# A change to a kernel

A Trainium2 kernel in raw Bass. Each change is traced through the code before it is run; then its result is given, and at the end why.

## The inputs

From the reference program:

~~~python
D_MODEL = 1024
BATCH = 1
SEQ = 256
DEPTH = 1
HEAD_DIM = 64
NSA_HEADS = 8
NSA_GROUPS = 2
NSA_REP = NSA_HEADS // NSA_GROUPS
CMP_BLOCK = 32
CMP_STRIDE = 16
CMP_HIDDEN = 256
SEL_BLOCK = 64
SEL_TOPK = 16
NSA_WINDOW = 512
NSA_QBLOCK = 128
SWA_HEADS = 8
SWA_KV_HEADS = 2
SWA_REP = SWA_HEADS // SWA_KV_HEADS
SWA_WINDOW = 128
SWA_QBLOCK = 128
D_FF = 4 * D_MODEL
NUM_BUCKETS = 32
MAX_DISTANCE = 1024
N_BIAS_HEADS = NSA_HEADS + SWA_HEADS
RMS_EPS = 1e-6
NSA_Q_DIM = NSA_HEADS * HEAD_DIM
NSA_KV_DIM = NSA_GROUPS * HEAD_DIM
SWA_Q_DIM = SWA_HEADS * HEAD_DIM
SWA_KV_DIM = SWA_KV_HEADS * HEAD_DIM
IN_SIZES = (NSA_Q_DIM,) + (NSA_KV_DIM,) * 6 + (3 * NSA_HEADS, SWA_Q_DIM, SWA_KV_DIM, SWA_KV_DIM, D_MODEL, D_MODEL)
IN_DIM = int(sum(IN_SIZES))
IN_OFFSETS = tuple(int(o) for o in np.cumsum(IN_SIZES)[:-1])
DEPTH_2 = 2
N_A_LAYERS = DEPTH_2 // 2
N_B_LAYERS = DEPTH_2 - N_A_LAYERS
POOL_WINDOWS = (2, 4, 8, 16)
N_POOL_GROUPS = len(POOL_WINDOWS)
HEAD_DIM_2 = 128
def setup_inputs(seed=0):
    out = dict(first_inputs(seed))
    for name, value in second_inputs(seed + 1).items():
        if name != "x":
            out[name + "_2"] = value
    return out
def setup_inputs(seed=0):
    import zlib
    import numpy as np
    out = dict(_drawn_inputs(seed))
    spreads = {}
    factors = {'attn_sinks': 6.858, 'kv_norm_2': 4.908, 'k_norm_2': 8.0, 'q_norm_2': 8.0}
    for name, (base, spread) in spreads.items():
        noise = np.random.default_rng([zlib.crc32(name.encode()), seed]).standard_normal(out[name].shape)
        drawn = base * np.exp(spread * noise) if base else spread * noise
        out[name] = jnp.asarray(drawn.astype(out[name].dtype))
    for name, factor in factors.items():
        out[name] = (out[name] * factor).astype(out[name].dtype)
    return out
~~~

## The kernel

This version passes the check below. Parts that the changes do not touch are left out, as marked.

~~~python
from contextlib import ExitStack
import math
import numpy as np
import concourse.bass as bass
from concourse import mybir
F32 = mybir.dt.float32
F32R = mybir.dt.float32r
ALU = mybir.AluOpType
ACT = mybir.ActivationFunctionType
AX = mybir.AxisListType
P = 128
T = 256
D = 1024
KT = D // P
HD = 64
# ... lines 16 to 19 left out
SLOT = 2048
NEG = -1.0e30
FLOOR = -1.0e29
EPS = 1e-6
# ... lines 24 to 30 stand in the diff
N_SLOTS = 0
for _n, _w in STAGES:
    START[_n] = N_SLOTS
# ... lines 34 to 49 left out
TWO_LOADS |= {START[name] + at for name in ("ffn0", "ffn1", "ffn2", "ffn3") for at, key in enumerate(FFN_ORDER)
              if key[0] == "g"}
def filled(n):
    return sum(32 if m in TWO_LOADS else 16 for m in range(n % 3, n + 1, 3))
PAIR_MODS = [(0, 1), (2, 3), (4, 5), (6, 7), (18, 19), (8, 17), (9, 10), (11, 12), (13, 14), (15, 16)]
# ... lines 55 to 63 stand in the diff
    JOBS_AT[START["out"] + _m] = (next(_jobs),)
# ... lines 65 to 71 stand in the diff
PIECES_AT = {}
PAIR_SUMMED = {}
def _piece(mod, half, b, col):
    first = mod[0] if half in ("sum", "turn") else mod
    pair = next(p for p, mods in enumerate(PAIR_MODS) if first in mods)
# ... lines 77 to 84 stand in the diff
                        (("ffn0", 5), (((6, 7), "turn", 7, 0),)),
                        ((3, 0), (((18, 19), "sum", 7, 0),)),
                        ((3, 1), (((18, 19), "turn", 7, 0),)),
# ... lines 88 to 113 left out
for _n, _w in (("ident", 128), ("ones", 128), ("causal", 256), ("cmpmask", 32),
               ("cos", 256), ("sin", 256)):
# ... lines 116 to 160 left out
def build(nc, A, cst_dram, onehot_dram, dmask_dram, band_dram, bias_dram, out):
    with ExitStack() as ctx:
        def sb(name, shape, dt=F32):
            return ctx.enter_context(nc.sbuf_tensor(name, shape, dt))
        def sem(name):
            return ctx.enter_context(nc.semaphore(name))
# ... lines 167 to 169 left out
        whi = sb("whi", [P, 3, SLOT], F32R)
        wlo = sb("wlo", [P, 3, SLOT], F32R)
        ada = sb("ada", [P, 2, SLOT])
        acc = sb("acc", [P, 3, SLOT])
        xt = sb("xt", [P, 2, D])
        full = sb("full", [P, KT, T])
        uhi = sb("uhi", [P, KT, T], F32R)
        ulo = sb("ulo", [P, KT, T], F32R)
        wide = sb("wide", [P, 4096])
        arena = sb("arena", [P, 5504])
        mix = sb("mix", [P, 2048])
        hsplit = sb("hsplit", [P, 2048], F32R)
# ... lines 182 to 185 left out
        mods = sb("mods", [P, NMOD, KT])
        scal = sb("scal", [P, 8, KT])
        st = sb("st", [P, 2, 8])
        csilu = sb("csilu", [P, KT])
# ... lines 190 to 196 stand in the diff
        bank = [ctx.enter_context(nc.psum_tensor(f"bank{i}", [P, 512], F32)) for i in range(8)]
        def const(name):
            return cst[:, CST[name][0]:CST[name][1]]
        ident, ones = const("ident"), const("ones")
        SA = {"ffn0": 0, "ffn1": 2, "kv": 3, "ffn2": 4, "moba": 5, "ffn3": 6}
        def cols(buf, a, *dims):
            n = int(np.prod(dims))
            v = buf[:, a:a + n]
            if len(dims) == 2:
                return v.rearrange("p (a b) -> p a b", a=dims[0])
            if len(dims) == 3:
                return v.rearrange("p (a b c) -> p a b c", a=dims[0], b=dims[1])
            return v
# ... lines 210 to 213 left out
        kT = cols(arena, 2048, 3, T)
        vv = cols(arena, 2816, 3, 2, P)
        kvr = cols(arena, 3584, 2, T)
        kvx = cols(arena, 4096, 2, 2, T)
        vcs = arena[0:16, 5120:5248].rearrange("p (g d) -> p g d", g=2)
# ... lines 219 to 226 stand in the diff
        relb = mix[0:32, 1280:1296]
        bvec = mix[0:16, 1600:1984]
        bias_nsa = cols(acc[:, 2, :], 0, NH, T)
        bias_swa = [cols(arena, 3584, 6, T), cols(cst, CST["cos"][0], 2, T)]
# ... lines 231 to 264 left out
        cst_in = sem("cst_in")
# ... lines 266 to 275 left out
        lo_done = sem("lo_done")
        pe_done = sem("pe_done")
# ... lines 278 to 285 left out
        late_done = sem("late_done")
# ... lines 287 to 289 left out
        u_turned = sem("u_turned")
# ... lines 291 to 294 left out
        u2_hi = sem("u2_hi")
        u2_lo = sem("u2_lo")
# ... lines 297 to 307 stand in the diff
        ckv_done = sem("ckv_done")
        bvec_mm = sem("bvec_mm")
# ... lines 310 to 316 stand in the diff
        mix_pre_done = sem("mix_pre_done")
        cs_mm = sem("cs_mm")
# ... lines 319 to 358 left out
        dve_own = sem("dve_own")
        act_own = sem("act_own")
        block = ctx.enter_context(nc.Block())
        def v8(buf, n):
            return buf[:, ring(n), :].rearrange("p (k c) -> p k c", k=8)
# ... lines 364 to 384 left out
        def late_loads():
            ada_rows = A["ada_b_2"].rearrange("l (r c) -> (l r) c", c=P)
            yield vrows[0:80, 1, :], ada_rows[0:80]
            yield vrows[0:64, 2, :], ada_rows[80:144]
            yield vrows[64:80, 2, :], A["kv_ada_b_2"].rearrange("(r c) -> r c", c=P)
            yield vrows[0:16, 3, :], A["cmp_pos_k"][0].rearrange("(r i) d -> r (i d)", i=2)
            yield vrows[16:32, 3, :], A["cmp_pos_v"][0].rearrange("(r i) d -> r (i d)", i=2)
# ... lines 392 to 398 stand in the diff
        N_CONSTS, N_LATE = len(list(const_loads())), len(list(late_loads()))
        ffn_layer = {"ffn0": (0, 0), "ffn1": (0, 1), "ffn2": (1, 0), "ffn3": (1, 1)}
# ... lines 401 to 409 left out
        G = START["gate"]
# ... lines 411 to 427 left out
        def wait_f(eng, v, t, c):
            if t == 1 and c == 1:
                eng.wait_ge(pe_done, F_END[v])
# ... lines 431 to 433 left out
        def _(sp):
            def slot(n, view, src):
                if before(n):
                    sp.wait_ge(lo_done, before(n))
                sp.dma_start(view(raw, n), src).then_inc(loaded[ring(n)], 16)
                for j in JOBS_AT.get(n, ()):
                    job(j)
            def job(j):
                pair, k = j // KT, j % KT
                rows = slice(k * P, k * P + P)
                if pair == 5:
                    src = A["ada_w_2"][:, rows, 8 * D:9 * D].rearrange("l p c -> p l c")
                elif pair == 4:
                    src = A["kv_ada_w_2"][rows, :].rearrange("p (a c) -> p a c", a=2)
# ... lines 448 to 463 stand in the diff
                else:
# ... lines 465 to 473 stand in the diff
            pair_jobs = PAIR_JOBS
            def up(n):
                s = UP + n
                w = A["w_up_nsa" if n % 2 else "w_up_swa"][0].rearrange("(g t d) c -> g d t c", g=2, d=HD)
                c0 = 512 * (n // 2)
                sp.wait_ge(lo_done, before(s))
                sp.dma_start(v4(raw, s)[0:HD], w[0][:, :, c0:c0 + 512]).then_inc(loaded[ring(s)], 16)
                sp.dma_start(v4(raw, s)[HD:P], w[1][:, :, c0:c0 + 512]).then_inc(loaded[ring(s)], 16)
# ... lines 482 to 503 left out
            def ffn(name):
# ... lines 505 to 507 left out
                for at, (kind, i, q) in enumerate(FFN_ORDER):
# ... lines 509 to 512 left out
                    sp.wait_ge(lo_done, before(n))
# ... lines 514 to 535 left out
            for t in range(2):
                for c in range(2):
                    sp.wait_ge(x_ready, 28 + 2 * t + c + 1)
                    sp.dma_start(out[0, t * P:(t + 1) * P, 512 * c:512 * c + 512],
                                 xt[:, t, 512 * c:512 * c + 512]).then_inc(out_dma, 16)
            sp.wait_ge(out_dma, 64)
        @block.gpsimd
# ... lines 543 to 550 stand in the diff
                           bvec.unsqueeze(1).to_broadcast([16, BIAS_COPIES, 384])).then_inc(bvec_out, 16)
            pool.wait_ge(in_taken, 3)
            for g in range(2):
                src = kvr[g * HD:(g + 1) * HD]
                pool.dma_start(kvx[0:HD, :, g, :], src).then_inc(kvx_in, 16)
                pool.dma_start(kvx[HD:P, :, g, 0:T - 1], src[:, :, 1:T]).then_inc(kvx_in, 16)
# ... lines 557 to 564 left out
            pool.wait_ge(blk_full, 2)
# ... lines 566 to 587 left out
            pool.dma_start(pool_g, A["norm_g_2"][0, 1].partition_broadcast(P)).then_inc(pool_in, 16)
# ... lines 589 to 602 left out
        def _(pe):
            def mm3(o, sh, sl, mh, ml, start, stop, skip=False):
                nc.tensor.matmul(o, sh, mh, start=start, stop=False, skip_group_check=skip)
                nc.tensor.matmul(o, sh, ml, start=False, stop=False, skip_group_check=skip)
                return nc.tensor.matmul(o, sl, mh, start=False, stop=stop, skip_group_check=skip)
            def tokens(t):
                return slice(t * P, (t + 1) * P)
# ... lines 610 to 612 left out
            def partition_sum(r):
                pair, which, mod, half, at, col = PIECES[r]
                pe.wait_ge(ada_used, KT * (pair + 1))
# ... lines 616 to 647 left out
            def turn_u(e, t):
                for c in range(2):
# ... lines 650 to 653 left out
                    ins.then_inc(u_turned, 1)
            def keep_busy(count, o):
                for _ in range(count):
                    nc.tensor.transpose(o[:, 0:P], ident, ident)
            def first_chunk(n, e, o):
                window(e, 0)
                if e == 2:
# ... lines 661 to 666 stand in the diff
                if e in (5, 7):
                    keep_busy(10 if e == 5 else 14, bank[3 if e == 7 else 6])
                for t in range(2):
                    for q in range(2):
                        pe.wait_ge(lo_done, n + q + 1)
# ... lines 672 to 674 left out
                        if t == 1:
                            ins.then_inc(pe_done, 1)
# ... lines 677 to 680 left out
            def u_slot(n, q, o):
                pe.wait_ge(lo_done, n + 1)
                for t in range(2):
                    for k in range(4):
                        ins = u_part(o[t][:], n, 4 * q + k, k, t, q == 0 and k == 0, q == 1 and k == 3)
                ins.then_inc(pe_done, 1)
                piece(n)
# ... lines 688 to 704 left out
            def down_wait(n, p):
                pe.wait_ge(lo_done, n + 1)
# ... lines 707 to 711 left out
            def down(n, p, first=False):
                down_wait(n, p)
                down_half(n, p, 0, first)
                down_half(n, p, 1, first).then_inc(pe_done, 1)
                piece(n)
            def down_last(n, p):
                down_wait(n, p)
                for t in range(2):
                    for c in range(2):
                        down_part(n, p, t, c, False, True).then_inc(pe_done if t and c else f_ready, 1)
                piece(n)
            pe.wait_ge(cst_in, 16)
            keep_busy(20, bank[6])
            pe.wait_ge(mix_pre_in, 16)
            nc.tensor.transpose(bank[7][:, 384:392], vrows[0:8, 0, :], ident[0:8, 0:8]).then_inc(mix_pre_t, 1)
            keep_busy(14, bank[6])
            for c in range(2):
                for t in range(2):
# ... lines 730 to 733 left out
                    ins.then_inc(u_turned, 1)
            pe.wait_ge(consts_in, 16 * (N_CONSTS - 1))
            pe.wait_ge(mix_pre_done, 1)
            nc.tensor.transpose(bank[7][:, 384:384 + NVEC], vrows[0:NVEC, 0, :], ident[0:NVEC, 0:NVEC]).then_inc(vec_t, 1)
            keep_busy(12, bank[6])
            def wide8(n, o, u_at=None):
                pe.wait_ge(lo_done, n + 1)
# ... lines 741 to 746 left out
                ins.then_inc(pe_done, 1)
                piece(n)
            def q_half(n, q, banks):
                pe.wait_ge(lo_done, n + 1)
                wh, wl = v4(whi, n), v4(wlo, n)
# ... lines 752 to 758 left out
                ins.then_inc(pe_done, 1)
            def first_half(q, banks):
                wh, wl = v4(whi, q), v4(wlo, q)
                pe.wait_ge(u_lo, 2 * q + 2)
                for k in range(4):
                    if k == 3:
                        pe.wait_ge(lo_done, q + 1)
                    else:
                        pe.wait_ge(tile_lo, 3 * q + k + 1)
                    for t in range(4):
                        m = slice(t * P, (t + 1) * P)
                        kk = 4 * q + k
# ... lines 771 to 785 stand in the diff
            first_half(1, bank[0:2])
            pe.wait_ge(vec_done, 1)
            pe.wait_ge(late_in, 16 * N_LATE)
            nc.tensor.matmul(bank[7][0:16, 0:384], relb, onehot, start=True, stop=True).then_inc(bvec_mm, 1)
            nc.tensor.transpose(bank[6][:, 128:208], vrows[0:80, 1, :], ident[0:80, 0:80])
            nc.tensor.transpose(bank[6][:, 208:288], vrows[0:80, 2, :], ident[0:80, 0:80])
            nc.tensor.transpose(bank[6][:, 288:320], vrows[0:32, 3, :], ident[0:32, 0:32]).then_inc(late_t, 1)
# ... lines 793 to 831 stand in the diff
                    nc.tensor.matmul(bank[4][g * HD:(g + 1) * HD, 256:256 + NCMP], w2[:, 0, m, :],
                                     h1[:, 0, m, g * NCMP:(g + 1) * NCMP], start=m == 0, stop=m == 1)
# ... lines 834 to 840 left out
            for t in range(4):
                for qt in range(2):
                    c = qt * 64 + t * 16
                    for g in range(2):
                        ins = nc.tensor.matmul(bank[4 + g][:, c:c + NCMP],
                                               qn[g * HD:(g + 1) * HD, t, qt * P:(qt + 1) * P],
                                               kcT[g * HD:(g + 1) * HD, 0:NCMP], start=True, stop=True)
# ... lines 848 to 853 stand in the diff
                    b = [2, 3, 6, 7][h // 2]
# ... lines 855 to 861 stand in the diff
                chunk, k = GATE_PARTS[i, place]
                n = G + 2 * chunk + k // 4
                if k == 0:
                    if chunk == 2:
                        pe.wait_ge(in_taken, 10)
                    else:
                        pe.wait_ge(o_taken, 2)
                if k % 4 == 0:
                    pe.wait_ge(lo_done, n + 1)
                for t in range(2):
                    ins = u_part(bank[(0 if chunk == 2 else 2) + t][:], n, k, k % 4, t, k == 0, k == 7)
                if k % 4 == 3:
                    ins.then_inc(pe_done, 1)
# ... lines 875 to 927 left out
            def first_values(i):
# ... lines 929 to 931 left out
                if 2 * i == NH:
                    pe.wait_ge(in_taken, 11)
# ... lines 934 to 961 left out
            for n in range(4):
                pe.wait_ge(lo_done, UP + n + 1)
                pe.wait_ge(o_lo, 2 if n == 0 else 4)
                if n == 2:
                    pe.wait_ge(in_taken, 12)
# ... lines 967 to 971 left out
                ins.then_inc(pe_done, 1)
# ... lines 973 to 980 left out
            for q in range(4):
                n = START["out"] + q
                pe.wait_ge(lo_done, n + 1)
# ... lines 984 to 1119 left out
            def q_slot(n, o, heads=()):
# ... lines 1121 to 1128 left out
                ins.then_inc(pe_done, 1)
# ... lines 1130 to 1148 left out
            for q in range(4):
                n = START["wo"] + q
                pe.wait_ge(lo_done, n + 1)
# ... lines 1152 to 1157 left out
                ins.then_inc(pe_done, 1)
            ffn("ffn3", 7)
        @block.scalar
        def _(act):
            own = [0]
            def link(ins):
                own[0] += 1
                ins.then_inc(act_own, 1)
                act.wait_ge(act_own, own[0])
            def conv(n):
                if n >= N_SLOTS:
                    return
                act.wait_ge(loaded[ring(n)], filled(n))
                if before(n):
                    act.wait_ge(pe_done, before(n))
                if n in QUERY_SLOTS:
                    for g in range(2):
                        ins = nc.scalar.activation(paired(whi, n, g), grouped(raw, n, g), ACT.Copy)
                else:
                    ins = nc.scalar.activation(whi[:, ring(n), :], raw[:, ring(n), :], ACT.Copy)
                ins.then_inc(hi_done, 1)
            def conv_tiles(n):
                act.wait_ge(loaded[ring(n)], filled(n))
                for k in range(4):
                    nc.scalar.activation(paired_tile(whi, n, k), grouped_tile(raw, n, k),
                                         ACT.Copy).then_inc(hi_done if k == 3 else tile_hi, 1)
# ... lines 1184 to 1211 left out
            def u_high(e, t):
                for c in range(2):
                    act.wait_ge(u_full, 4 * turned(e) + 2 * t + c + 1)
                    s = slice(4 * c, 4 * c + 4)
                    nc.scalar.activation(uhi[:, s, t * P:(t + 1) * P], full[:, s, t * P:(t + 1) * P],
                                         ACT.Copy).then_inc(u_hi, 1)
            def turn(v, n, normed=False, silu=False):
# ... lines 1219 to 1243 left out
            def first_high(c):
                for t in range(2):
                    act.wait_ge(u_full, 2 * c + t + 1)
                    s = slice(4 * c, 4 * c + 4)
                    nc.scalar.activation(uhi[:, s, t * P:(t + 1) * P], full[:, s, t * P:(t + 1) * P],
                                         ACT.Copy).then_inc(u_hi, 1)
            first_high(0)
            conv_tiles(0)
            first_high(1)
            conv_tiles(1)
# ... lines 1254 to 1262 stand in the diff
                    ins = nc.scalar.activation(qn[:, 2 * n:2 * n + 2, :], o[:], ACT.Copy, scale=HD ** -0.5)
                elif n in (3, 4):
# ... lines 1265 to 1273 stand in the diff
                if n in (1, 4):
                    take_in(n - 1)
# ... lines 1276 to 1287 stand in the diff
                    ins = nc.scalar.activation(gates[:, t, 512 * chunk:512 * chunk + 512],
# ... lines 1289 to 1302 stand in the diff
            conv(G + 3)
            take_gates(0)
            conv(G + 4)
# ... lines 1306 to 1309 left out
            for q in range(4):
                nc.scalar.activation(pcT[:, 2 * q:2 * q + 2, :], bank[[2, 3, 6, 7][q]][0:NCMP, :],
                                     ACT.Copy).then_inc(cs_done, 1)
            def o_high(dst, src):
                nc.scalar.activation(dst, src, ACT.Copy).then_inc(o_hi, 1)
# ... lines 1315 to 1326 left out
            def first_copies(i):
                for u in (2 * i, 2 * i + 1):
# ... lines 1329 to 1331 left out
                    nc.scalar.activation(prob1T[u % 2], bank[6 + u % 2][:, 0:384], ACT.Copy).then_inc(s_copied, 1)
            for i in range(NP + 2):
# ... lines 1334 to 1343 left out
                if i == 6:
                    act.wait_ge(s_pv, NH)
                    for q in range(2):
                        nc.scalar.activation(o_swa[:, 2 * q:2 * q + 2, :], bank[2 + q][:], ACT.Copy).then_inc(o_taken, 1)
# ... lines 1348 to 1351 left out
                if i in (11, 12):
                    q = i - 11
                    act.wait_ge(o_taken, 2)
                    act.wait_ge(pe_done, G + 7)
# ... lines 1356 to 1361 left out
            for c in (2, 0, 3, 1):
                act.wait_ge(in_taken, 9 + c)
# ... lines 1364 to 1369 left out
            def y_high(c):
                for q in (2 * c, 2 * c + 1):
                    act.wait_ge(y_turned, q + 1)
                    nc.scalar.activation(uhi[:, 2 * q:2 * q + 2, :], bank[4 + q][:], ACT.Copy).then_inc(y_hi, 1)
            act.wait_ge(pe_done, UP + 3)
# ... lines 1375 to 1377 left out
            act.wait_ge(pe_done, UP + 4)
# ... lines 1379 to 1383 left out
            def h_high(p):
                act.wait_ge(h_turned, p + 1)
                if p >= 2:
                    act.wait_ge(pe_done, PIECE_SLOT[p - 2] + 1)
                nc.scalar.activation(hb(p)[0], bank[6][:], ACT.Copy).then_inc(h_hi, 1)
            def take_hidden(i):
                act.wait_ge(pe_done, START["mlp"] + MLP_AT["g", i, 1] + 1)
# ... lines 1391 to 1406 left out
            def ffn(name):
                b, p0, c0 = START[name], PIECE0[name], CHUNK0[name]
                for at, (kind, i, q) in enumerate(FFN_ORDER[:-2]):
                    if (kind, q) == ("g", 0) and i > 0:
                        h_high(p0 + i - 1)
                    if (kind, q) == ("g", 1):
                        act.wait_ge(pe_done, b + at + 1)
# ... lines 1414 to 1422 left out
            for t in range(2):
# ... lines 1424 to 1429 left out
                for c in range(2):
                    act.wait_ge(u_turned, 12 + 2 * t + c + 1)
# ... lines 1432 to 1565 left out
        def _(dve):
            own = [0]
            def link(ins):
                own[0] += 1
                ins.then_inc(dve_own, 1)
                dve.wait_ge(dve_own, own[0])
# ... lines 1572 to 1583 left out
            def conv(n):
                if n >= N_SLOTS:
                    return
                dve.wait_ge(hi_done, n + 1)
                if n in QUERY_SLOTS:
                    for g in range(2):
                        ins = nc.vector.tensor_tensor(paired(wlo, n, g), grouped(raw, n, g),
                                                      paired(whi, n, g).bitcast(F32), ALU.subtract)
                else:
                    ins = nc.vector.tensor_tensor(wlo[:, ring(n), :], raw[:, ring(n), :],
                                                  whi[:, ring(n), :].bitcast(F32), ALU.subtract)
                ins.then_inc(lo_done, 1)
                for j in JOBS_AT.get(n, ()):
                    job(j)
            def conv_half(n, half):
# ... lines 1599 to 1603 left out
                if half:
                    ins.then_inc(lo_done, 1)
# ... lines 1606 to 1629 left out
            def take_sums(pieces):
                dve.wait_ge(ada_sum, pieces[-1] + 1)
                for r in pieces:
# ... lines 1633 to 1643 left out
                    elif half is None:
                        nc.vector.tensor_tensor(mods[:, m, :], bank[at][:, col:col + KT], adab[:, KT * m:KT * m + KT],
                                                ALU.add).then_inc(mods_done, 1)
                    else:
                        dve.wait_ge(row_in[f"c{m}"], 16)
                        c = crow[ROW_OF[m]][:, 512 * half:512 * half + 512]
                        nc.vector.scalar_tensor_tensor(out=c, in0=bank[at][:], scalar=0.0 if m == 3 else 1.0, in1=c,
                                                       op0=ALU.add, op1=ALU.add).then_inc(mods_done, 1)
# ... lines 1652 to 1670 left out
            def add_x(v, t, c):
# ... lines 1672 to 1676 left out
                nc.vector.tensor_tensor(xt[:, t, s], xt[:, t, s], mix_t[:, t, s], ALU.add).then_inc(x_ready, 1)
# ... lines 1678 to 1689 left out
            def make_full(e, t, g, shift):
                for c in range(2):
                    dve.wait_ge(u_turned, 4 * e + 2 * t + c + 1)
                    affine(full, t, c, g, shift, u_full)
            def u_low(e, t):
                for c in range(2):
                    dve.wait_ge(u_hi, 4 * e + 2 * t + c + 1)
                    s = slice(4 * c, 4 * c + 4)
                    nc.vector.tensor_tensor(ulo[:, s, t * P:(t + 1) * P], full[:, s, t * P:(t + 1) * P],
                                            uhi[:, s, t * P:(t + 1) * P].bitcast(F32), ALU.subtract).then_inc(u_lo, 1)
# ... lines 1700 to 1705 left out
            def turn(v, n, g, shift):
# ... lines 1707 to 1713 left out
                if v != 2:
                    conv(n + 1)
# ... lines 1716 to 1721 stand in the diff
            dve.wait_ge(root0, 1)
            for c in range(2):
# ... lines 1724 to 1726 left out
            def first_full(c):
                for t in range(2):
                    dve.wait_ge(u_turned, 2 * c + t + 1)
# ... lines 1730 to 1734 left out
            def first_low(c):
                for t in range(2):
                    dve.wait_ge(u_hi, 2 * c + t + 1)
                    s = slice(4 * c, 4 * c + 4)
                    nc.vector.tensor_tensor(ulo[:, s, t * P:(t + 1) * P], full[:, s, t * P:(t + 1) * P],
                                            uhi[:, s, t * P:(t + 1) * P].bitcast(F32), ALU.subtract).then_inc(u_lo, 1)
            def conv_tile(n, k):
# ... lines 1742 to 1745 left out
                nc.vector.tensor_tensor(paired_tile(wlo, n, k), grouped_tile(raw, n, k), paired_tile(whi, n, k).bitcast(F32),
                                        ALU.subtract).then_inc(lo_done if k == 3 else tile_lo, 1)
# ... lines 1748 to 1760 left out
            nc.vector.tensor_copy(adab[:], bank[6][:, 128:288])
            nc.vector.tensor_copy(posx[:].rearrange("p a b -> p (a b)"), bank[6][:, 288:320]).then_inc(late_done, 1)
# ... lines 1763 to 1768 stand in the diff
            dve.wait_ge(kvx_in, 64)
            for a in range(2):
                entries = blk[:, a, :].rearrange("p (i g j) -> p i g j", i=16, g=2)
                for g in range(2):
                    tok = kvx[:, a, g, :].rearrange("p (j i r) -> p i j r", i=8, r=2)
                    for s in range(2):
                        ins = nc.vector.tensor_tensor(
# ... lines 1776 to 1787 stand in the diff
            def over_blocks(a):
                return a.unsqueeze(3).to_broadcast([P, 2, 8, NCMP])
# ... lines 1790 to 1801 left out
            nc.vector.tensor_tensor(E, E, over_blocks(S[0]), ALU.subtract).then_inc(cs_dve, 1)
# ... lines 1803 to 1807 left out
            dve.wait_ge(gate_done, 1)
# ... lines 1809 to 1831 left out
            def o_low(q, o):
                s = slice(2 * q, 2 * q + 2)
                nc.vector.tensor_tensor(ulo[:, s, :], o, uhi[:, s, :].bitcast(F32), ALU.subtract).then_inc(o_lo, 1)
            def bank_o(q):
                return bank[q][:].rearrange("p (a b) -> p a b", a=2)
            def first_sums(i):
                for u in (2 * i, 2 * i + 1):
# ... lines 1839 to 1850 left out
                    nc.vector.tensor_tensor_reduce(pr[:, 129:385], bank[4 + u % 2][:, P:384], b, -1.0, least,
                                                   ALU.add, ALU.min, sm[:, 1:2]).then_inc(s_max, 1)
# ... lines 1853 to 1883 left out
            def gated(n, c0, banks):
                dve.wait_ge(pe_done, UP + n + 1)
# ... lines 1886 to 1889 left out
            def y_sum(c):
                dve.wait_ge(y_taken, 2 * c + 2)
                s = gates[:, :, 512 * c:512 * c + 512]
                nc.vector.tensor_tensor(s, s, gates[:, :, D + 512 * c:D + 512 * c + 512], ALU.add).then_inc(y_full, 1)
            def y_low(c):
                for q in (2 * c, 2 * c + 1):
                    dve.wait_ge(y_hi, q + 1)
                    s = slice(2 * q, 2 * q + 2)
                    nc.vector.tensor_tensor(ulo[:, s, :], bank[4 + q][:].rearrange("p (a b) -> p a b", a=2),
                                            uhi[:, s, :].bitcast(F32), ALU.subtract).then_inc(y_lo, 1)
# ... lines 1900 to 2125 left out
~~~

## The check

Each version is built for the chip and then run in the instruction-level simulator with its race detector on. The run must end, and the outputs must be finite and agree with the reference within bounds. A version can fail by a data race, a semaphore race, a deadlock, NaN or inf, wrong values, a read of memory that it has not written, or a refusal by the build. The simulator fills memory that was never written with NaN and refuses most reads of bytes that still belong to an earlier tile.

## Change 1, to the kernel above

~~~diff
--- before.py
+++ after.py
@@ -24,7 +24,7 @@
 NMOD = 20
 MLP_N = FF // 512
 FFN_N = FF2 // 256
-STAGES = (("in", 8), ("cmp", 4), ("gate", 8), ("up", 4), ("out", 4), ("mlp", 4 * MLP_N), ("ffn0", 3 * FFN_N),
+STAGES = (("in", 8), ("gate", 8), ("up", 4), ("out", 4), ("mlp", 4 * MLP_N), ("ffn0", 3 * FFN_N),
           ("pool", 1), ("ffn1", 3 * FFN_N), ("kv", 8), ("ffn2", 3 * FFN_N), ("wq", 4), ("wo", 4),
           ("ffn3", 3 * FFN_N))
 START = {}
@@ -55,9 +55,6 @@
 N_JOBS = 8 * len(PAIR_MODS)
 JOBS_AT = {}
 _jobs = iter(range(N_JOBS))
-for _s, _c in ((START["cmp"] + 2, 1), (START["gate"], 1), (START["gate"] + 2, 1), (START["gate"] + 3, 1),
-               (START["gate"] + 5, 1)):
-    JOBS_AT[_s] = tuple(next(_jobs) for _ in range(_c))
 PAIR_JOBS = [next(_jobs) for _ in range(5)]
 UP_JOB = next(_jobs)
 for _m in range(4):
@@ -65,7 +62,8 @@
     if _m == 1:
         OUT_JOB = next(_jobs)
 for _n in ("mlp", "ffn0", "ffn1", "ffn2"):
-    for _m in list(range(2, 32, 2)) + [31]:
+    _odd = [5, 9, 13, 17, 21, 31] if _n == "mlp" else [31]
+    for _m in sorted(list(range(2, 32, 2)) + _odd):
         JOBS_AT[START[_n] + _m] = (next(_jobs),)
 PIECES = []
 WINDOW = {}
@@ -77,8 +75,11 @@
     PIECES.append((pair, PAIR_MODS[pair].index(first), mod, half, b, col))
     PAIR_SUMMED[pair] = len(PIECES)
 for _where, _pieces in (((1, 0), (((0, 1), "sum", 7, 0),)),
-                        ((1, 1), (((0, 1), "turn", 7, 0), (2, 0, 4, 0), (2, 1, 5, 0), (3, 0, 6, 0))),
-                        (("mlp", 3), ((3, 1, 7, 0),)),
+                        ((1, 1), (((0, 1), "turn", 7, 0),)),
+                        (("mlp", 10), ((2, 0, 7, 0),)),
+                        (("mlp", 12), ((2, 1, 7, 0),)),
+                        (("mlp", 14), ((3, 0, 7, 0),)),
+                        (("mlp", 16), ((3, 1, 7, 0),)),
                         ((2, 0), ((4, 0, 6, 0), (4, 1, 7, 0))),
                         ((2, 1), ((5, 0, 4, 0), (5, 1, 5, 0))),
                         (("ffn0", 3), (((6, 7), "sum", 7, 0),)),
@@ -190,7 +191,8 @@
         eps = sb("eps", [P, 1])
         sinks = sb("sinks", [P, 8])
         gate3 = sb("gate3", [P, 2, 24])
-        wg = sb("wg", [P, KT, 24])
+        wgs = sb("wgs", [P, KT * 24 + 8])
+        four = sb("four", [P, 32])
         h1 = sb("h1", [P, 2, 2, 32])
         kcT = sb("kcT", [P, 16])
         cmpS = sb("cmpS", [P, 3, 16])
@@ -219,8 +221,9 @@
         w2 = cols(arena, 5248, 2, 2, HD)
         cmpE = cols(acc[:, 1, :], 0, 2, 8, 16)
         blk = cols(mix, 0, 2, 480)
-        bparts = [hsplit[:, 0:996], hsplit[:, 996:1992]]
-        hrow = cols(mix, 1024, 2, T)[0:30]
+        wg = cols(wgs, 0, KT, 24)
+        w1s = [[ada[:, 0, :], ada[:, 1, :]], [wide[:, 0:SLOT], wide[:, SLOT:2 * SLOT]]]
+        gate_parts, h_parts = full[:, 0, :], [full[:, 1, :], full[:, 2, :]]
         vrows = cols(mix, 0, 4, P)
         onehot = mix[0:32, 512:896]
         dmask = mix[0:16, 896:1280]
@@ -297,11 +300,14 @@
         in_taken = sem("in_taken")
         kvx_in = sem("kvx_in")
         gate_mm = sem("gate_mm")
+        gate_summed = sem("gate_summed")
+        gate_copied = sem("gate_copied")
+        w1_in = [sem(f"w1_in{a}") for a in range(2)]
+        cmp_mm = sem("cmp_mm")
+        h_copied = sem("h_copied")
+        four_ready = sem("four_ready")
         gate_done = sem("gate_done")
         blk_full = sem("blk_full")
-        blk_hi = sem("blk_hi")
-        blk_lo = sem("blk_lo")
-        gelu_done = sem("gelu_done")
         h1_turned = sem("h1_turned")
         h1_done = sem("h1_done")
         ckv_mm = sem("ckv_mm")
@@ -310,7 +316,6 @@
         bvec_done = sem("bvec_done")
         bvec_out = sem("bvec_out")
         bias_in = sem("bias_in")
-        parts_clear = sem("parts_clear")
         rotary_in = sem("rotary_in")
         mix_pre_in = sem("mix_pre_in")
         mix_pre_t = sem("mix_pre_t")
@@ -392,7 +397,7 @@
             yield relb, A["rel_bias"]
             yield onehot, onehot_dram
             yield dmask, dmask_dram
-            yield wg[:], A["w_in"][0].rearrange("(k p) c -> p k c", p=P)[:, :, 1280:1304]
+            yield wg, A["w_in"][0].rearrange("(k p) c -> p k c", p=P)[:, :, 1280:1304]
             yield w2[:, 0], A["cmp_w2_k"][0].rearrange("(m p) d -> p m d", p=P)
             yield w2[:, 1], A["cmp_w2_v"][0].rearrange("(m p) d -> p m d", p=P)
             yield sinks[:], A["attn_sinks"].partition_broadcast(P).rearrange("p a h -> p (a h)")
@@ -448,16 +453,25 @@
                 else:
                     layer, at = (0, pair) if pair < 4 else (1, pair - 6)
                     src = A["ada_w_2"][layer, rows, 2 * at * D:2 * (at + 1) * D].rearrange("p (a c) -> p a c", a=2)
-                if j >= 2:
+                if j < 2:
+                    sp.wait_ge(cmp_mm, 1)
+                else:
                     sp.wait_ge(ada_used, j - 1)
                 sp.dma_start(ada[:, j % 2, :].rearrange("p (a c) -> p a c", a=2), src).then_inc(ada_loaded[j % 2], 16)
             w_in = A["w_in"][0].rearrange("(k p) c -> p k c", p=P)
             q1, q2_ = 1304, 2072
-            starts = {2: 512, 5: 768, 6: 1024, 7: q1 + 512}
+            starts = {2: 512, 5: 1024, 6: 768, 7: q1 + 512}
             sp.dma_start(ident, cst_dram[:, 0:P]).then_inc(cst_in, 16)
             for t in range(2):
                 sp.dma_start(xt[:, t, :], A["x"][0, t * P:(t + 1) * P, :]).then_inc(x_in[t], 16)
+            w1 = [A[name][0].rearrange("(s k p) c -> s p k c", p=P, k=8) for name in ("cmp_w1_k", "cmp_w1_v")]
             for n in range(8):
+                if n in (5, 7):
+                    a = (n - 5) // 2
+                    if a:
+                        sp.wait_ge(u_turned, 4)
+                    for h in range(2):
+                        sp.dma_start(w1s[a][h].rearrange("p (k c) -> p k c", k=8), w1[a][h]).then_inc(w1_in[a], 16)
                 if n in QUERY_SLOTS:
                     c0, q = QUERY_SLOTS[n]
                     slot(n, v4, w_in[:, 4 * q:4 * q + 4, c0:c0 + 512])
@@ -465,9 +479,6 @@
                     slot(n, v8, w_in[:, :, starts[n]:starts[n] + 256])
                 if n == 2:
                     sp.dma_start(cst[:, P:CST["cos"][0]], cst_dram[:, P:CST["cos"][0]]).then_inc(cst_rest, 16)
-            w1 = [A[name][0].rearrange("(s k p) c -> s p k c", p=P, k=8) for name in ("cmp_w1_k", "cmp_w1_v")]
-            for n in range(4):
-                slot(START["cmp"] + n, v8, w1[n // 2][n % 2])
             for n in range(8):
                 c0 = q2_ + 512 * (n // 2)
                 slot(G + n, v4, w_in[:, 4 * (n % 2):4 * (n % 2) + 4, c0:c0 + 512])
@@ -543,8 +554,6 @@
         def _(pool):
             for dst, src in late_loads():
                 pool.dma_start(dst, src).then_inc(late_in, 16)
-            for a in range(2):
-                nc.gpsimd.memset(bparts[a][:, 960:996].bitcast(F32), 0.0).then_inc(parts_clear, 1)
             pool.wait_ge(bvec_done, 1)
             pool.wait_ge(loaded[ring(6)], filled(6))
             pool.dma_start(bias_dram.rearrange("q h c -> h q c"),
@@ -661,6 +670,8 @@
                     keep_busy(18, bank[5])
                 turn_u(e, 0)
                 window(e, 1)
+                if e == 1:
+                    keep_busy(8, bank[6])
                 if e == 4:
                     pe.wait_ge(x_ready, 16)
                     keep_busy(8, bank[3])
@@ -771,15 +782,24 @@
                         ins = mm3(banks[t // 2][:, (t % 2) * T:(t % 2 + 1) * T], wh[:, k, m], wl[:, k, m], uhi[:, kk, :],
                                   ulo[:, kk, :], kk == 0 and t % 2 == 0, kk == KT - 1, skip=True)
                 ins.then_inc(pe_done, 1)
-            def k_and_v(n):
+            def keys(n):
                 pe.wait_ge(lo_done, n + 1)
                 wh, wl = v8(whi, n), v8(wlo, n)
-                o = bank[n % 6]
                 for k in range(KT):
-                    mm3(o[:, 0:T], wh[:, k, 0:P], wl[:, k, 0:P], uhi[:, k, :], ulo[:, k, :], k == 0, k == KT - 1)
+                    ins = mm3(bank[n % 6][:, 0:T], wh[:, k, 0:P], wl[:, k, 0:P], uhi[:, k, :], ulo[:, k, :], k == 0, k == KT - 1)
+                return ins
+            def values_of_two():
+                wh, wl = (w[:, 0:3:2, :].rearrange("p s (k c) -> p s k c", k=8)[:, :, :, P:2 * P] for w in (whi, wlo))
                 for t in range(2):
                     for k in range(KT):
-                        ins = mm3(o[:, T + t * P:T + (t + 1) * P], uhi[:, k, tokens(t)], ulo[:, k, tokens(t)],
+                        ins = mm3(bank[5 * (1 - t)][:, T:2 * T], uhi[:, k, tokens(t)], ulo[:, k, tokens(t)], wh[:, :, k, :],
+                                  wl[:, :, k, :], k == 0, k == KT - 1)
+                ins.then_inc(pe_done, 2)
+            def values(n):
+                wh, wl = v8(whi, n), v8(wlo, n)
+                for t in range(2):
+                    for k in range(KT):
+                        ins = mm3(bank[n % 6][:, T + t * P:T + (t + 1) * P], uhi[:, k, tokens(t)], ulo[:, k, tokens(t)],
                                   wh[:, k, P:2 * P], wl[:, k, P:2 * P], k == 0, k == KT - 1)
                 ins.then_inc(pe_done, 1)
             first_half(0, bank[0:2])
@@ -793,39 +813,44 @@
             wide8(2, bank[2])
             q_half(3, 0, bank[3:5])
             q_half(4, 1, bank[3:5])
-            for n in (5, 6, 7):
-                pe.wait_ge(in_taken, n - 4)
-                k_and_v(n)
+            pe.wait_ge(in_taken, 1)
+            keys(5)
+            pe.wait_ge(in_taken, 2)
+            keys(6)
+            values_of_two()
+            pe.wait_ge(in_taken, 3)
+            keys(7)
+            values(7)
+            pe.wait_ge(late_done, 1)
+            pe.wait_ge(four_ready, 1)
+            for k in range(KT):
+                c = 32 * (k % 4)
+                ins = nc.tensor.matmul(bank[6][c:c + 32, 0:T], wgs[:, 24 * k:24 * k + 32], full[:, k, :], start=k < 4,
+                                       stop=k >= 4, skip_group_check=True)
+            ins.then_inc(gate_mm, 1)
             pe.wait_ge(in_taken, 6)
-            pe.wait_ge(parts_clear, 2)
-            pe.wait_ge(late_done, 1)
             for a in range(2):
-                pe.wait_ge(blk_lo, a + 1)
+                pe.wait_ge(w1_in[a], 32)
+                pe.wait_ge(blk_full, a + 1)
                 for ii in range(16):
-                    n = START["cmp"] + 2 * a + ii // 8
-                    if ii % 8 == 0:
-                        pe.wait_ge(lo_done, n + 1)
-                    c = 30 * ii
-                    ins = mm3(bank[4 + a][0:HD, 0:T], bparts[a][:, c:c + HD], bparts[a][:, 480 + c:480 + c + HD],
-                              v8(whi, n)[:, ii % 8, :], v8(wlo, n)[:, ii % 8, :], ii == 0, ii == 15)
-                    if ii % 8 == 7:
-                        ins.then_inc(pe_done, 1)
-                    if a == 0 and ii in (1, 3, 5, 6):
-                        t, k0 = ((0, 0), (0, 4), (1, 0), (1, 4))[(1, 3, 5, 6).index(ii)]
-                        for k in range(k0, k0 + 4):
-                            ins = nc.tensor.matmul(bank[6][:, 256 + 24 * t:280 + 24 * t], full[:, k, tokens(t)], wg[:, k, :],
-                                                   start=k == 0, stop=k == KT - 1)
-                        if (t, k0) == (1, 4):
-                            ins.then_inc(gate_mm, 1)
+                    c, at = 32 * (ii % 4), 480 * a + 30 * ii
+                    ins = nc.tensor.matmul(bank[4 + a][c:c + 32, 0:T], mix[:, at:at + 32],
+                                           w1s[a][ii // 8][:, T * (ii % 8):T * (ii % 8 + 1)], start=ii < 4, stop=ii >= 12,
+                                           skip_group_check=True)
+                ins.then_inc(cmp_mm, 1)
+            pe.wait_ge(gate_copied, 1)
+            for t in range(2):
+                ins = nc.tensor.matmul(bank[6][:, 256 + 24 * t:280 + 24 * t], gate_parts[:, tokens(t)], four[:, 0:24],
+                                       start=True, stop=True)
+            ins.then_inc(gate_summed, 1)
+            for a in range(2):
+                pe.wait_ge(h_copied, a + 1)
+                for m in range(2):
+                    ins = nc.tensor.matmul(bank[7][:, 32 * (2 * a + m):32 * (2 * a + m) + 30],
+                                           h_parts[a][:, m * P:(m + 1) * P], four[:, 0:30], start=True, stop=True)
+            ins.then_inc(h1_turned, 1)
             pe.wait_ge(in_taken, 8)
             u_slot(G, 0, bank[0:2])
-            pe.wait_ge(gate_done, 1)
-            for a in range(2):
-                pe.wait_ge(gelu_done, a + 1)
-                for m in range(2):
-                    ins = nc.tensor.transpose(bank[6][:, 32 * (2 * a + m):32 * (2 * a + m) + 30],
-                                              hrow[:, a, m * P:(m + 1) * P], ident[0:30, 0:30])
-            ins.then_inc(h1_turned, 1)
             pe.wait_ge(h1_done, 1)
             for g in range(2):
                 for m in range(2):
@@ -848,6 +873,7 @@
             ins.then_inc(cs_mm, 1)
             pe.wait_ge(in_taken, 9)
             u_slot(G + 2, 0, bank[0:2])
+            u_slot(G + 3, 1, bank[0:2])
             pe.wait_ge(cs_prob, 1)
             for h in range(NH):
                 for qt in range(2):
@@ -855,7 +881,6 @@
                     c = (h % 2) * T + qt * P
                     ins = nc.tensor.transpose(bank[b][0:NCMP, c:c + P], cmpE[:, qt, h, 0:NCMP], ident)
             ins.then_inc(cs_turned, 1)
-            u_slot(G + 3, 1, bank[0:2])
             def gate_part(i, place):
                 if (i, place) not in GATE_PARTS:
                     return
@@ -1254,9 +1279,6 @@
             conv(2)
             act.wait_ge(vec_done, 1)
             nc.scalar.activation(csilu[:], vec[:, VEC["c"]:VEC["c"] + 8], ACT.Silu).then_inc(c_ready, 1)
-            def entries_hi(a):
-                act.wait_ge(blk_full, a + 1)
-                nc.scalar.activation(bparts[a][:, 0:480], blk[:, a, :], ACT.Copy).then_inc(blk_hi, 1)
             def take_in(n):
                 o = bank[n % 6]
                 if n in (0, 1):
@@ -1265,9 +1287,12 @@
                     ins = nc.scalar.activation(qs[:, 2 * n - 6:2 * n - 4, :], o[:], ACT.Copy, scale=HD ** -0.5)
                 elif n == 2:
                     ins = nc.scalar.activation(kvr, o[:], ACT.Copy)
+                elif n == 7:
+                    nc.scalar.activation(kT[:, 2, :], o[:, 0:T], ACT.Copy)
+                    ins = nc.scalar.activation(vv[:, 2, :, :], o[:, T:2 * T], ACT.Copy)
                 else:
-                    nc.scalar.activation(kT[:, n - 5, :], o[:, 0:T], ACT.Copy)
-                    ins = nc.scalar.activation(vv[:, n - 5, :, :], o[:, T:2 * T], ACT.Copy)
+                    nc.scalar.activation(kT[:, 6 - n, :], o[:, 0:T], ACT.Copy)
+                    ins = nc.scalar.activation(vv[:, 0:2, n - 5, :], o[:, T:2 * T].rearrange("p (s d) -> p s d", s=2), ACT.Copy)
                 ins.then_inc(in_taken, 1)
             for n in range(8):
                 act.wait_ge(pe_done, n + 1)
@@ -1276,12 +1301,13 @@
                 if n not in (0, 3):
                     take_in(n)
                 conv(n + 3)
-                if n == 6:
-                    entries_hi(0)
-                    entries_hi(1)
             act.wait_ge(gate_mm, 1)
+            nc.scalar.activation(gate_parts, bank[6][:, 0:T], ACT.Copy).then_inc(gate_copied, 1)
+            for a in range(2):
+                act.wait_ge(cmp_mm, a + 1)
+                nc.scalar.activation(h_parts[a], bank[4 + a][:, 0:T], ACT.Copy).then_inc(h_copied, 1)
+            act.wait_ge(gate_summed, 1)
             nc.scalar.activation(gate3[:], bank[6][:, 256:304], ACT.Sigmoid).then_inc(gate_done, 1)
-            conv(START["cmp"] + 3)
             def take_gates(chunk):
                 act.wait_ge(pe_done, G + 2 * chunk + 2)
                 for t in range(2):
@@ -1289,14 +1315,10 @@
                                                bank[(2 if chunk == 3 else 0) + t][:], ACT.Copy)
                 ins.then_inc(in_taken, 1)
             nc.scalar.preload_act_table_set(GELU)
-            for a in range(2):
-                act.wait_ge(pe_done, START["cmp"] + 2 * a + 2)
-                nc.scalar.activation(hrow[:, a, :], bank[4 + a][0:30, 0:T], ACT.Gelu_apprx_tanh).then_inc(gelu_done, 1)
-                conv(G + a)
-            conv(G + 2)
             act.wait_ge(h1_turned, 1)
             nc.scalar.activation(h1[:].rearrange("p a m c -> p (a m) c")[:, :, 0:30],
-                                 bank[6][:, 0:P].rearrange("p (a c) -> p a c", a=4)[:, :, 0:30], ACT.Copy).then_inc(h1_done, 1)
+                                 bank[7][:, 0:P].rearrange("p (a c) -> p a c", a=4)[:, :, 0:30],
+                                 ACT.Gelu_apprx_tanh).then_inc(h1_done, 1)
             act.wait_ge(ckv_mm, 1)
             nc.scalar.activation(kcT[:, 0:NCMP], bank[4][:, 256:256 + NCMP], ACT.Copy)
             nc.scalar.activation(vcs[0:NCMP, :, :], bank[5][0:NCMP, 256:256 + 2 * HD], ACT.Copy).then_inc(ckv_done, 1)
@@ -1716,6 +1738,7 @@
                 make_full(v, 1, g, shift)
                 u_low(v, 1)
             nc.vector.memset(eps[:], EPS).then_inc(eps_ready, 1)
+            nc.vector.memset(wgs[:, KT * 24:KT * 24 + 8], 0.0)
             dve.wait_ge(mix_pre_t, 1)
             nc.vector.tensor_copy(vec[:, 0:8], bank[7][:, 384:392]).then_inc(mix_pre_done, 1)
             dve.wait_ge(mix_pre_done, 1)
@@ -1763,6 +1786,11 @@
             link(nc.vector.tensor_scalar(sinks[:], sinks[:], -1.0, None, ALU.mult))
             dve.wait_ge(bvec_mm, 1)
             nc.vector.tensor_tensor(bvec, bank[7][0:16, 0:384], dmask, ALU.add).then_inc(bvec_done, 1)
+            link(nc.vector.memset(mix[:, 960:962], 0.0))
+            dve.wait_ge(cst_in, 16)
+            link(nc.vector.tensor_tensor(four[:], ident[:, 0:32], ident[:, 32:64], ALU.add))
+            link(nc.vector.tensor_tensor(four[:], four[:], ident[:, 64:96], ALU.add))
+            nc.vector.tensor_tensor(four[:], four[:], ident[:, 96:P], ALU.add).then_inc(four_ready, 1)
             dve.wait_ge(c_ready, 1)
             for n in range(3, 8):
                 conv(n)
@@ -1776,12 +1804,7 @@
                             entries[:, 8 * s:8 * s + 8, g, :], tok[:, :, s:s + NCMP, 0],
                             posx[:, a, 8 * s:8 * s + 8].unsqueeze(2).to_broadcast([P, 8, NCMP]), ALU.add)
                 ins.then_inc(blk_full, 1)
-            def entries_lo(a):
-                dve.wait_ge(blk_hi, a + 1)
-                nc.vector.tensor_tensor(bparts[a][:, 480:960], blk[:, a, :], bparts[a][:, 0:480].bitcast(F32), ALU.subtract).then_inc(blk_lo, 1)
-            entries_lo(0)
-            entries_lo(1)
-            for n in range(START["cmp"], G + 3):
+            for n in range(G, G + 3):
                 conv(n)
             E = cmpE[:, :, :, 0:NCMP]
             S = [cmpS[:, i, :].rearrange("p (t h) -> p t h", t=2) for i in range(3)]
~~~

### Trace

1. Hunks in the diff's order.
- `STAGES` loses `"cmp"`; `G` goes from 12 to 8 and every later slot falls by 4.
- `JOBS_AT` loses five early entries; mlp gains slots 5, 9, 13, 17, 21.
- Pieces 2 and 3 move to mlp 10, 12, 14, 16, all in bank 7.
- New SBUF: `wgs` [P,200] and `four` [P,32].
- New views: `wg` in `wgs`, `w1s` over `ada` and `wide`, `gate_parts`/`h_parts` over `full[:, 0..2, :]`. `bparts` and `hrow` go.
- Semaphores added: `gate_summed`, `gate_copied`, `w1_in[2]`, `cmp_mm`, `h_copied`, `four_ready`. Removed: `blk_hi`, `blk_lo`, `gelu_done`, `parts_clear`.
- SP: first two jobs wait `cmp_mm`; slots 5 and 6 swap columns; w1 loads into `w1s` before slots 5 and 7.
- Pool: the memsets of `bparts` go.
- PE: `keys`, `values_of_two`, `values`; plain fp32 gate and compress matmuls in 32-row strips of banks 6, 4, 5; sums through `four`; `u_slot(G + 3)` moves ahead of the `cmpE` transposes.
- ACT: new `take_in` routes, copies into `full`, Gelu moved to bank 7.
- DVE: memsets of `wgs[:, 192:200]` and `mix[:, 960:962]`, `four` built, `entries_lo` dropped, convs from G.

2. Job count. Before: 5 + 5 + 1 + 4 + 1 + 4·16 = 80. After: 5 + 1 + 4 + 1 + 21 + 3·16 = 80, equal to `N_JOBS`. Pair 1 is jobs 8..15; job 15 stands at mlp+8, and the first piece of pair 1 is at mlp 10. Pair 2 starts with job 16 in `acc[:, 0, :]`, at mlp+9. The DVE side of `take_sums` placement is left out.

3. Slots 5 and 6. Slot 5 is ring 2 with columns 1024 on; slot 6 is ring 0 with columns 768 on. `w[:, 0:3:2, :]` gives s=0 as slot 6 and s=1 as slot 5. For t=0 the output is `bank[5][:, 256:512]`, for t=1 `bank[0][:, 256:512]`. `take_in(5)` copies keys to `kT[:, 1]` and bank 5's values to `vv[:, 0:2, 0]`; `take_in(6)` uses `kT[:, 0]` and `vv[:, 0:2, 1]`. The old code had 768 at index 0 and 1024 at index 1, so the mapping is kept. The later `start` clears bits and not data, as the Trainium skill's PSUM page states, so finished keys in columns 0:256 stay.

4. Can `pe_done` stall, going from 5 straight to 7? PE needs `lo_done` 7 for slot 6. ACT issues `conv(5)` at n=2 and `conv(6)` at n=3, after `pe_done` 3 and 4. Neither needs count 6. After the jump, ACT's waits for 6 and 7 both pass and `conv(8)` overwrites ring 2 only after both slots were read. The cycle does not exist. The increment is 2 on a compute instruction; the skill's overview lists compute increments as 1, and whether the builder refuses 2 is not printed.

5. Gate path. k=7 reads `wgs[:, 168:200]`; 0:192 comes from the late DMA, 192:200 from the DVE memset, which precedes `four_ready` in DVE's order. Outputs go to strips 0, 32, 64, 96, with start for k 0..3 and a second add for k 4..7; start clears only its quadrant. Bank 6 columns 128:320 were read before `late_done`, which PE awaits. `four[p, j]` is 1 where p % 32 = j, so `four[:, 0:24]` sums the four strips and gives zero weight to rows 24..31. `gate_parts` overwrites `full[:, 0]` only after `gate_mm`, the last read of `full` by that group. The sum lands in columns 256:304 as before. Good.

6. w1 buffers. `w1s[0]` fills `ada` first; jobs 0 and 1 wait `cmp_mm` 1, attached to ii=15 of a=0. `w1s[1]` fills `wide` after `u_turned` 4. PE waits `w1_in[a]` 32, two DMAs of 16, the full count. Other early users of `wide` are in left-out lines.

7. Compress operands. `blk = cols(mix, 0, 2, 480)`: a=0 occupies columns 0:480 and a=1 columns 480:960. The stationary operand is `mix[:, at:at + 32]` with `at = 480 * a + 30 * ii`, two columns wider than an entry.
- a=0, ii=0: 0:32. 
- a=0, ii=7: 210:242, still within 0:480.
- a=0, ii=15: 450:482, so columns 480 and 481 belong to a=1.
- a=1, ii=15: 930:962; 960:962 is the new memset, linked and before `four_ready`.

8. Who writes 480 and 481, and is that ordered before the a=0 read? DVE writes `entries[:, 8 * s:8 * s + 8, g, :]` for a=1 at s=0, g=0, i=0, j=0 and 1, which are exactly columns 480 and 481. `ins.then_inc(blk_full, 1)` comes after each a, so `blk_full` 1 does not cover these writes and `blk_full` 2 does. PE executes `pe.wait_ge(blk_full, a + 1)`, which for a=0 is 1. Its other waits just ahead of the a=0 group, from `keys(7)` on, are `lo_done` 8, `late_done`, `four_ready`, `in_taken` 6 and `w1_in[0]`. DVE's `conv(7)` and `four_ready` precede the blk loop; `in_taken` comes from ACT, which waits PE; `w1_in[0]` comes from a DMA that SP issues after waiting for `lo_done` 2 at most. None carries the a=1 writes.

9. Could the reverse order hold, DVE waiting for PE's a=0 group? DVE's blk loop waits only `kvx_in` 64, and then runs both values of a. No `cmp_mm` wait stands there. So the read of 480:482 and the DVE write are unordered either way. Rows 30 and 31 of each strip get zero weight in `four[:, 0:30]`, so the finite numbers would not change, but the accesses still conflict. Before the write those columns hold `vrows` leftovers only on partitions 0..31; an early read would meet unwritten bytes on the others. With fifteen matmuls ahead of it, the read usually comes late, which hides the values but orders nothing.

10. The old code had the same two stages safe: it read `bparts[a]` separately and waited `blk_lo`. Its wide 64-column read ran into that a's own low half and the cleared tail. The removed waits were per buffer; the new read crosses the buffer border.

11. Hidden turn. `h_parts[a]` is written after `cmp_mm` a+1 and summed to bank 7 columns 0:128 after `h_copied`. Bank 7's last reader, the `bvec` add, precedes `four_ready`. Gelu after the linear sum is the correct order. Moving `u_slot(G + 3)` needs `conv(G+3)`, which ACT issues earlier than anything waiting on `cs_turned` in the printed lines; the part between is left out.

12. Weighing: the values trace as correct and the counters run. The certain fault is the missing order between PE's a=0, ii=15 read of `mix[:, 480:482]` and DVE's a=1 entry write. The increment of 2 and the left-out lines are lesser doubts. The forecast is that the race detector reports a data race in SBUF.

Verdict before the run: it fails with a data race (chance of passing: 14 in 100).

### Result

The version failed with a data race.

~~~text
RaceCondition: Single-core race (core 0)
WRITE(mix) without proper synchronization with prior op READ(mix) which is DVE instruction #29, but this WRITE is only synchronized with DVE instructions through #28.
Prior Instruction I-9455 : DVE TensorTensor wait:S[bvec_mm]>=1 out=[dt.float32@mix_set+1600:[[2048, 16], [1, 384]]] in=[dt.float32@bank7_set:[[512, 16], [1, 384]], dt.float32@mix_set+896:[[2048, 16], [1, 384]]] op=AluOpType.add  update:S[bvec_done]++1
Current Instruction I-9456 : DVE Memset out=[dt.float32@mix_set+960:[[2048, 128], [1, 2]]] mode=Const constant=0  update:S[dve_own]++1
~~~

## Trying a fix

The message names two DVE instructions. I-9455, the `bvec` add, reads `dmask`, `mix[0:16, 896:1280]`. I-9456, the added `memset(mix[:, 960:962], 0.0)`, writes two of those columns on all 128 partitions, so they meet on partitions 0..15. The read is DVE instruction #29; the memset's waits cover only #28. The add increments `bvec_done`, but DVE never waits on it before the memset, and the `link` comes after the write. DVE must wait for `bvec_done` 1 there; the later blk writes are already ordered through Pool's `bvec_done` wait and `kvx_in`. The same border slip stands on PE, as step 8 found: the a=0 read of columns 480:482 needs `blk_full` 2.

~~~diff
--- before.py
+++ after.py
@@ -832,5 +832,5 @@
             for a in range(2):
                 pe.wait_ge(w1_in[a], 32)
-                pe.wait_ge(blk_full, a + 1)
+                pe.wait_ge(blk_full, 2)
                 for ii in range(16):
                     c, at = 32 * (ii % 4), 480 * a + 30 * ii
@@ -1787,4 +1787,5 @@
             dve.wait_ge(bvec_mm, 1)
             nc.vector.tensor_tensor(bvec, bank[7][0:16, 0:384], dmask, ALU.add).then_inc(bvec_done, 1)
+            dve.wait_ge(bvec_done, 1)
             link(nc.vector.memset(mix[:, 960:962], 0.0))
             dve.wait_ge(cst_in, 16)
~~~

The first wait orders the memset after the `dmask` read, and `bvec_done` is raised by the instruction just before it, so it cannot deadlock. The second covers both entry buffers before PE's first read; DVE's blk loop waits only `kvx_in` 64, so no cycle arises. No count changes. Remaining risk lies in faults hidden behind the first: early users of `wide`, the moved `u_slot(G + 3)`, the piece moves, and precision of the plain fp32 matmuls. Chance of passing: 77 in 100.

The patched version passed the check.

The run confirms that both waits together satisfy the check; the patched version was not run on a chip. The wait on `bvec_done` cures the reported fault. The wait for `blk_full` 2 orders the pair of step 8; neither hunk was run alone. The wait for `blk_full` 2 gives up PE's start on `a` = 0 while DVE still writes the `a` = 1 entries; only the read of `ii` = 15 crosses the border and needs it. The memset could instead follow `dve.wait_ge(kvx_in, 64)`, which Pool's `bvec_done` wait already orders.

## Why change 1 failed

The rule is the message's: of two DVE accesses to the same bytes, at least one of them a write, the second must come after a wait or an explicit drain that covers the first's completion, directly or through another engine. Program order on DVE does not count. A `link` makes later instructions wait for its own instruction; its wait comes after that instruction, so the memset's own `link` cannot hold the memset back.

Before the change, the cleared tail stood in `hsplit`, written by Pool, and DVE's next printed writes over `dmask` were the blk entries, which come after `kvx_in`.

Whether a chip is harmed by the reported pair stays unclear. The Trainium skill's VectorE page measures same-engine read-after-write as unsafe; this pair is a write after a read.

The trace in hindsight. The outcome was forecast rightly, but from another pair than the reported one: steps 8, 9 and 12 decided it on PE's read of `mix[:, 480:482]`, which the message does not name.

Step 7 met the faulty line and closed it with "960:962 is the new memset, linked and before `four_ready`". It looked forward to PE's read and not back to what DVE had just read there.

The pair of steps 8 and 9 is real by the code, and the patched version removes it with `blk_full` 2.

Step 2's buffer for job 16 rests on left-out lines. The patched version settles the doubts over the `pe_done` increment of 2, the `wide` users and the moved `u_slot(G + 3)` for this check.

To carry over. When a change adds a write, such as a memset, to a buffer carved into several views, list every view that covers those columns. Then find, before the write, a wait or an explicit drain that covers each earlier read or write of them, directly or through another engine, even when both run on the Vector engine.
